# A change to a kernel

A Trainium2 kernel in raw Bass. Each change is traced through the code before it is run; then its result is given, and at the end why.

## The inputs

From the reference program:

~~~python
D_MODEL = 1024
BATCH = 1
SEQ = 128
DEPTH = 1
DEC_BATCH = 1
DEC_SEQ = 512
PAST_LEN = 128
GRID_W = 64
HEAD_DIM = 64
N_HEADS = 8
N_KV_HEADS = 2
ATTN_W = N_HEADS * HEAD_DIM
KV_W = N_KV_HEADS * HEAD_DIM
D_CONV = D_MODEL // 2
MIX_W = ATTN_W + D_CONV
IN_W = ATTN_W + 2 * KV_W + 2 * D_CONV
CONV_WIDTH = 31
CONV_PAD = CONV_WIDTH // 2
Q_BLOCK = 128
ROPE_THETA = 10000.0
ROPE_AXIS_DIM = HEAD_DIM // 2
N_EXPERTS = 16
CAPACITY_FACTOR = 2
D_FF_EXPERT = 1024
EPS = 1e-6
kernel_name = "hybrid_dit_gqa_conformer_ecmoe_step"
_drawn_inputs = setup_inputs
def setup_inputs(seed: int = 0) -> dict:
    key = jax.random.key(seed)
    ks = jax.random.split(key, 24)
    f32 = jnp.float32
    nrm = lambda k, s, sc: jax.random.normal(k, s, f32) * sc
    gain = lambda k, s: 1.0 + 0.05 * jax.random.normal(k, s, f32)
    return {
        "x_prompt": nrm(ks[0], (BATCH, SEQ, D_MODEL), 1.0),
        "x_sample": nrm(ks[1], (DEC_BATCH, DEC_SEQ, D_MODEL), 1.0),
        "c": nrm(ks[2], (DEC_BATCH, D_MODEL), 1.0),
        "c_ctx": nrm(ks[3], (D_MODEL,), 1.0),
        "cache_k": nrm(ks[4], (DEC_BATCH, DEPTH, PAST_LEN, N_KV_HEADS, HEAD_DIM), 1.0),
        "cache_v": nrm(ks[5], (DEC_BATCH, DEPTH, PAST_LEN, N_KV_HEADS, HEAD_DIM), 1.0),
        "w_mod": nrm(ks[6], (DEPTH, D_MODEL, 6 * D_MODEL), 0.5 * D_MODEL ** -0.5),
        "b_mod": nrm(ks[7], (DEPTH, 6 * D_MODEL), 0.01),
        "g_pre_mix": gain(ks[8], (DEPTH, D_MODEL)),
        "g_post_mix": gain(ks[9], (DEPTH, D_MODEL)),
        "g_pre_ffn": gain(ks[10], (DEPTH, D_MODEL)),
        "g_post_ffn": gain(ks[11], (DEPTH, D_MODEL)),
        "w_in": nrm(ks[12], (DEPTH, D_MODEL, IN_W), D_MODEL ** -0.5),
        "q_norm": gain(ks[13], (DEPTH, HEAD_DIM)),
        "k_norm": gain(ks[14], (DEPTH, HEAD_DIM)),
        "conv_w": nrm(ks[15], (DEPTH, CONV_WIDTH, D_CONV), CONV_WIDTH ** -0.5),
        "conv_b": nrm(ks[16], (DEPTH, D_CONV), 0.01),
        "conv_ln_g": gain(ks[17], (DEPTH, D_CONV)),
        "conv_ln_b": nrm(ks[18], (DEPTH, D_CONV), 0.01),
        "w_out": nrm(ks[19], (DEPTH, MIX_W, D_MODEL), MIX_W ** -0.5),
        "w_router": nrm(ks[20], (DEPTH, D_MODEL, N_EXPERTS), D_MODEL ** -0.5),
        "w_gate": nrm(ks[21], (DEPTH, N_EXPERTS, D_MODEL, D_FF_EXPERT), D_MODEL ** -0.5),
        "w_up": nrm(ks[22], (DEPTH, N_EXPERTS, D_MODEL, D_FF_EXPERT), D_MODEL ** -0.5),
        "w_down": nrm(ks[23], (DEPTH, N_EXPERTS, D_FF_EXPERT, D_MODEL), D_FF_EXPERT ** -0.5),
    }
def setup_inputs(seed=0):
    import zlib
    import numpy as np
    out = dict(_drawn_inputs(seed))
    spreads = {}
    factors = {'g_post_ffn': 3.901, 'q_norm': 8.0, 'conv_b': 2.798, 'conv_ln_b': 2.85}
    for name, (base, spread) in spreads.items():
        noise = np.random.default_rng([zlib.crc32(name.encode()), seed]).standard_normal(out[name].shape)
        drawn = base * np.exp(spread * noise) if base else spread * noise
        out[name] = __import__('jax').numpy.asarray(drawn.astype(out[name].dtype))
    for name, factor in factors.items():
        out[name] = (out[name] * factor).astype(out[name].dtype)
    return out
~~~

## The kernel

This version passes the check below. Parts that the changes do not touch are left out, as marked.

~~~python
import numpy as np
import concourse.bass as bass
import concourse.mybir as mybir
P = 128
D = 1024
KC = D // P
NLAT, NCTX = 512, 128
NTOK = NLAT + NCTX
LT = NLAT // P
NT = NTOK // P
HD, NH, NKV = 64, 8, 2
AW, KVW, DC = NH * HD, NKV * HD, 512
CC = DC // P
CD = CC - 2
TAPS, PAD = 31, 15
NE, F = 16, 1024
CL, CP = 2 * NLAT // NE, 2 * NCTX // NE
CS = CL + CP
EPS = 1e-6
PRODS = 3
HALF = 512
MOD_CHUNKS = 6 * KC
RING = 8
PRE = 6
GROUP = 4
UNITS = 6
QR = 32
GS = -(-CS // QR)
CSP = GS * QR
QN = D // (GS + 1)
CU = PAD + NLAT + PAD + NCTX + PAD
CY = NLAT + PAD + NCTX
CTX_Y = NLAT + PAD
TILES = [4, 0, 1, 2, 3]
SCAT0 = 16 * NT
def tok(i):
    return slice(i * P, (i + 1) * P)
def ycols(i):
    return slice(CTX_Y, CTX_Y + P) if i == LT else slice(i * P, (i + 1) * P)
def build(nc, a, outs):
    F32, U32 = mybir.dt.float32, mybir.dt.uint32
    ALU, ACT, AX = mybir.AluOpType, mybir.ActivationFunctionType, mybir.AxisListType
    def sb(name, shape, dt=F32):
        return nc.alloc_sbuf_tensor(name, shape, dt)
    def sem(name):
        return nc.alloc_semaphore(name)
    ring = sb("ring", [P, RING, KC * HALF])
    scratch = ring[:, PRE:RING, :].rearrange("p s n -> p (s n)")
    xn = scratch[:, 0:NT * D].rearrange("p (t d) -> p t d", d=D)
    xjunk = scratch[:, NT * D:(NT + 1) * D]
    at = 0
# ... lines 52 to 66 left out
    kT = sb("kT", [P, NTOK + P])
# ... lines 68 to 80 left out
    mod = sb("mod", [P, MOD_CHUNKS, 2])
    a1 = sb("a1", [P, KC, 2])
    a2 = sb("a2", [P, KC, 2])
# ... lines 84 to 103 left out
    topv = sb("topv", [NE, CS])
    topi = sb("topi", [NE, CS], U32)
# ... lines 106 to 110 left out
    affT = kT[0:NE, 0:NTOK]
# ... lines 112 to 123 left out
    attnT = big[:, 4:8, :]
    flat = big[:].rearrange("p c n -> p (c n)")
    BUF = KC * CSP
    xT = [flat[:, i * BUF:(i + 1) * BUF].rearrange("p (c n) -> p c n", n=CSP) for i in range(2)]
# ... lines 128 to 130 left out
    a2x = flat[:, 5 * BUF:5 * BUF + KC * CS].rearrange("p (c n) -> p c n", n=CS)
    gq = flat[0:NE, 5 * BUF + KC * CS:5 * BUF + KC * CS + GS * P].rearrange("p (r n) -> p r n", n=P)
    assert 5 * BUF + KC * CS + GS * P <= KC * NTOK
    sh2x = v[:].rearrange("p t n -> p (t n)")[:, 0:KC * CS].rearrange("p (c n) -> p c n", n=CS)
# ... lines 135 to 138 left out
    ps = nc.alloc_psum_tensor("ps", [P, 8, 512], F32)
    def two(bank):
        return ps[:, bank:bank + 2, :].rearrange("p b n -> p (b n)")[:, 0:GS * QN]
    PCND = 0
    PB_MOD = 2 * KC
    PG = PB_MOD + MOD_CHUNKS
    PCB = PG + 4 * KC
    PLG, PLB, PROWS = PCB + CC, PCB + 2 * CC, PCB + 3 * CC
    table = nc.dram_tensor("norm_rows", [NTOK, D], F32).ap()
    accum = nc.dram_tensor("expert_sum", [NTOK, D], F32).ap()
# ... lines 149 to 152 left out
    def cols(w, c0, n):
        return w[:, c0:c0 + n].rearrange("(k p) n -> p k n", p=P)
# ... lines 155 to 160 left out
    U_GT, U_A, U_KV, U_Q, U_MOD, U_WO = 4, 5, 6, 7, 8, 16
    NPRE = len(pre_units)
    assert NPRE % PRE == 0
    def slot(s, n=HALF):
        return ring[:, s, 0:KC * (n if n < HALF else HALF)].rearrange("p (k n) -> p k n", n=n)
    landed = [sem(f"landed{s}") for s in range(RING)]
# ... lines 167 to 194 left out
    ln_mm, ln_cen, ln_sq_ok, ln_rs_ok, ln_yn, ln_th, conv_ok = (
        sem(n) for n in ("ln_mm", "ln_cen", "ln_sq_ok", "ln_rs_ok", "ln_yn", "ln_th", "conv_ok"))
# ... lines 197 to 199 left out
    x2T_mm, h2_act, h2_dve, rt_mm, rt_mx, rt_ex, aff_ok, affT_mm, affT_ok = (
        sem(n) for n in ("x2T_mm", "h2_act", "h2_dve", "rt_mm", "rt_mx", "rt_ex", "aff_ok", "affT_mm", "affT_ok"))
# ... lines 202 to 212 left out
    act_step, dve_step, zero_ok = sem("act_step"), sem("dve_step"), sem("zero_ok")
    def stepper(eng, s):
        count = [0]
        def step(ins):
            count[0] += 1
            ins.then_inc(s, 1)
            eng.wait_ge(s, count[0])
        return step
    heads = [(t, i, h) for t, i in enumerate(TILES) for h in range(NH)]
    NU = len(heads)
    BETWEEN = {9: "mod8", 11: "mod9", 13: "mod10", 15: "mod11", 27: "mean", 29: "var", 31: "rstd",
               34: "gain0", 35: "gain1"}
    CONV_AT = range(2, 26, 2)
    LN_SQ_AT = 28
    SILU_AT, GATE_AT = 33, 38
# ... lines 228 to 237 left out
    def _(sp):
        sp.dma_start(prow[0:KC, :], a["c"][0].rearrange("(c p) -> c p", p=P)).then_inc(cond_in, 16)
        sp.dma_start(prow[KC:2 * KC, :], a["c_ctx"].rearrange("(c p) -> c p", p=P)).then_inc(cond_in, 16)
        for n, src in enumerate(pre_units):
# ... lines 242 to 251 left out
            if n == PRE:
# ... lines 253 to 255 left out
                for h in range(NH + NKV):
                    src_ = a["q_norm" if h < NH else "k_norm"]
                    sp.dma_start(gain[:, h * HD:(h + 1) * HD], src_[0:1, :].to_broadcast([P, HD])).then_inc(tab_in, 16)
                sp.dma_start(wr[:], a["w_router"][0].rearrange("(k p) e -> p k e", p=P)).then_inc(wr_in, 16)
                sp.dma_start(pick2, a["pick2"]).then_inc(pick2_in, 16)
            if n >= PRE:
                sp.wait_ge(pre_used, n - PRE + 1)
            sp.dma_start(slot(n % PRE, src.shape[2]), src).then_inc(landed[n % PRE], 16)
        def unit(j, w, e, half):
            src = a[w][0, e].rearrange("(h k p) n -> h p k n", p=P, h=2)[half]
            sp.dma_start(slot(j % RING, D), src).then_inc(landed[j % RING], 16)
        for half in range(2):
            sp.wait_ge(units_used, half + 1)
            unit(half, "w_gate", 0, half)
        def group(b, last):
            for q in range(GROUP):
                e = b * GROUP + q
                n = 2 + UNITS * q
                for w, after in (("w_up", 0), ("w_gate", 1), ("w_down", 0)):
                    if after and last and q == GROUP - 1:
                        continue
                    for half in range(2):
                        sp.wait_ge(units_used, b * (GROUP * UNITS) + (n + 1))
                        unit(n, w, e + after, half)
                        n += 1
# ... lines 281 to 292 left out
    def _(pool):
        step = stepper(pool, pool_step)
# ... lines 295 to 298 left out
        def root(n, src, dst, scale, ready, value, done):
            pool.wait_ge(ready, value)
            tmp = ms[:, n[0]:n[1]]
            step(nc.gpsimd.tensor_scalar(tmp, src, scale, EPS, ALU.mult, ALU.add))
            nc.gpsimd.tensor_tensor(dst, tmp, nhalf[:].to_broadcast([P, n[1] - n[0]]), ALU.pow).then_inc(done, 1)
# ... lines 304 to 314 left out
        def conv(n):
            for k in range(taps[0], min(TAPS, taps[0] + n)):
                pool.wait_ge(prod_ok, k + 1)
                if k > 1:
                    pool.wait_ge(add_ok, k - 1)
                nc.gpsimd.tensor_tensor(y[:, CC - 1, :], y[:, CC - 1, :], taps_out[:, k % PRODS, :], ALU.add).then_inc(add_ok, 1)
            taps[0] = min(TAPS, taps[0] + n)
        taps2 = [1]
        def conv2(n):
            for k in range(taps2[0], min(TAPS, taps2[0] + n)):
                pool.wait_ge(prod2_ok, k + 1)
                if k > 1:
                    pool.wait_ge(add2_ok, k - 1)
                nc.gpsimd.tensor_tensor(y[:, CC - 2, :], y[:, CC - 2, :], taps_out2[:, k % PRODS, :], ALU.add).then_inc(add2_ok, 1)
            taps2[0] = min(TAPS, taps2[0] + n)
# ... lines 330 to 339 left out
        for t in range(NT):
# ... lines 341 to 345 left out
            if t == 3:
                pool.wait_ge(ln_ms, 1)
                nc.gpsimd.tensor_tensor(ln_rs[:], ln_m[:], nhalf[:].to_broadcast([P, NT]), ALU.pow).then_inc(ln_rs_ok, 1)
            pool.wait_ge(rowsum_ok, t + 1)
            if t >= 1:
# ... lines 351 to 353 left out
            nc.gpsimd.tensor_copy(rinv_rep.rearrange("p (h d) -> p h d", d=HD),
                                  rinv[:, t, :].unsqueeze(2).to_broadcast([P, NH, HD])).then_inc(rep_ok, 1)
        for t in range(NT):
            for n, ready, done in ((NT + t, oss_ok, ors_ok), (2 * NT + t, xss_ok, xrs_ok)):
# ... lines 358 to 360 left out
        def gather(q, value, gvalue, first):
            pool.wait_ge(picked, value)
            if not first:
                pool.wait_ge(xgT_mm, gvalue)
            pool.sem_inc(pool_turn, 1)
            nc.gpsimd.indirect_dma_start(
                out=xg[0:CS, q % 2, :], out_offset=None, in_=table,
                in_offset=bass.IndirectOffsetOnAxis(ap=idx_of[q][:, :1], axis=0)).then_inc(gathered[q % 2], 16)
# ... lines 369 to 371 left out
        gather(1, 2, 0, True)
        def group(b, last):
            for q in range(GROUP):
                e = b * GROUP + q
                if not (last and q >= 2):
                    gather((q + 2) % GROUP, e + 3, e + 1, False)
                pool.wait_ge(ye_act, e + 2)
                pool.wait_ge(ye_dve, e * GS + 2 * GS)
                pool.wait_ge(scattered, e * 16 + SCAT0)
                pool.sem_inc(pool_turn, 1)
                nc.gpsimd.indirect_dma_start(
                    out=accum, out_offset=bass.IndirectOffsetOnAxis(ap=idx_of[q][:, :1], axis=0),
                    in_=ys[:, q % 2, :], in_offset=None, compute_op=ALU.add).then_inc(scattered, 16)
# ... lines 385 to 394 left out
    def _(act):
        step = stepper(act, act_step)
# ... lines 397 to 399 left out
        nc.scalar.activation(cond_t[:], pcol[:, 0:2 * KC], ACT.Tanh, scale=0.5).then_inc(cond_tanh, 1)
        def mod_rows(m, bank, dst):
            act.wait_ge(mod_mm, m + 1)
            if m % 4 >= 2:
                act.wait_ge(modrow_mm, m - 1)
            nc.scalar.activation(dst[:, m % 2, :], ps[:, bank, :], ACT.Copy).then_inc(modrow_ok, 1)
        mod_rows(0, 2, modrow_a)
        mod_rows(1, 3, modrow_a)
# ... lines 408 to 414 left out
        for c in range(0, KC, 2):
            act.wait_ge(xT_mm, c + 1)
            nc.scalar.activation(big[:, c, 0:NLAT], ps[:, 4 + c % 4, :], ACT.Identity,
                                 scale=a1[:, c, 0:1], bias=mod[:, c, 0:1]).then_inc(hT_act, 1)
        act.wait_ge(xT_mm, KC + 1)
        for c in range(4):
            nc.scalar.activation(big[:, c, NLAT:NTOK], ps[:, 0, c * P:(c + 1) * P], ACT.Identity,
                                 scale=a1[:, c, 1:2], bias=mod[:, c, 1:2]).then_inc(hT_act, 1)
        for c in range(CC):
            act.wait_ge(glu_mm, c + 1)
# ... lines 425 to 430 left out
        def products(n):
            for k in range(taps[0], min(TAPS, taps[0] + n)):
                if k == 0:
                    nc.scalar.activation(y[:, c3, :], u[:, c3, 0:CY], ACT.Identity, scale=cw[:, 0, c3:c3 + 1],
                                         bias=pcol[:, PCB + c3:PCB + c3 + 1]).then_inc(prod_ok, 1)
                else:
                    if k > PRODS:
                        act.wait_ge(add_ok, k - PRODS)
                    nc.scalar.activation(taps_out[:, k % PRODS, :], u[:, c3, k:k + CY], ACT.Copy,
                                         scale=cw[:, k, c3:c3 + 1]).then_inc(prod_ok, 1)
            taps[0] = min(TAPS, taps[0] + n)
# ... lines 442 to 455 left out
        def copies(t):
# ... lines 457 to 463 left out
            nc.scalar.activation(qk[:, t % 2, 0:AW].rearrange("p (j g d) -> p g j d", g=2, d=HD),
                                 ps[:, 4 + t % 2, :].rearrange("p (g j d) -> p g j d", g=2, d=HD), ACT.Copy).then_inc(qkv_cp, 1)
            nc.scalar.activation(qk[:, t % 2, AW:NTOK], ps[:, 6 + t % 2, 0:KVW], ACT.Copy).then_inc(qkv_cp, 1)
            nc.scalar.activation(v[:, i if i < LT else NT, :], ps[:, 6 + t % 2, KVW:2 * KVW], ACT.Copy).then_inc(qkv_cp, 1)
            act.wait_ge(qkv_cp, 3 * t + 2)
# ... lines 469 to 471 left out
        def transposed(t):
            i = TILES[t]
            act.wait_ge(qkT_mm, 2 * (t + 1))
            nc.scalar.activation(qT[:, :, tok(i)], ps[:, t % 2, :].rearrange("p (j n) -> p j n", n=P), ACT.Copy).then_inc(qkT_cp, 1)
            at = NTOK if i == LT else i * P
            nc.scalar.activation(kT[:, at:at + P], ps[:, 2, 0:P], ACT.Copy).then_inc(qkT_cp, 1)
        for t in range(NT):
            products(4)
            copies(t)
            if t == 1:
                act.wait_ge(rope_ok, 1)
                act.dma_start(new_k[0, 0].rearrange("s h d -> s (h d)"), qk[:, 0, AW:NTOK]).then_inc(new_k_done, 16)
            products(2)
            if t >= 1:
# ... lines 486 to 492 left out
        def g_out(base, n, bank):
            act.wait_ge(g_mm, base + n + 1)
            nc.scalar.activation(gtile[:, n // 2, (n % 2) * 512:(n % 2 + 1) * 512], ps[:, bank, :], ACT.Copy).then_inc(g_ok, 1)
        def exp(n):
            t, i, h = heads[n]
            w = P if i == LT else NTOK
            act.wait_ge(max_ok, n + 1)
            if n < 2:
                act.wait_ge(conv_pool, 1)
            else:
                act.wait_ge(t_mm, n - 1)
            s = s_buf[n]
            step(nc.scalar.activation(prob[:, n % 2, 0:w], ps[:, s:s + 2, :].rearrange("p b n -> p (b n)")[:, 0:w],
                                      ACT.Exp, bias=nmax[:, n:n + 1], accum_out=rsum[:, n:n + 1]))
            act.sem_inc(exp_ok, 1)
        def first_four(n):
            w = P if heads[n][1] == LT else 512
            act.wait_ge(t_mm, n + 1)
            if n >= 4:
                act.wait_ge(pv_mm, (n - 4) // 2 + 1)
            elif n == 0:
                act.wait_ge(qkT_mm, 2 * NT)
            nc.scalar.activation(probT[:, n % 4, 0:w], ps[:, 4, 0:w], ACT.Copy).then_inc(pt_act, 1)
        def sums_out(t):
            act.wait_ge(rinvT_mm, t + 1)
            if t >= 1:
                act.wait_ge(o_norm, t)
            nc.scalar.activation(rinvT, ps[:, 7, :], ACT.Copy).then_inc(rinvT_ok, 1)
        for n in range(NU + 4):
# ... lines 522 to 532 left out
            if n == LN_SQ_AT:
                act.wait_ge(ln_cen, 2)
                nc.scalar.activation(ln_sq[:, :, 0:NLAT], y[:, :, 0:NLAT], ACT.Square).then_inc(ln_sq_ok, 1)
                nc.scalar.activation(ln_sq[:, :, NLAT:NTOK], y[:, :, CTX_Y:CY], ACT.Square).then_inc(ln_sq_ok, 1)
            c = n - SILU_AT
            if 0 <= c < CC:
# ... lines 539 to 547 left out
            if n >= NH + 1 and (n - 1) % NH == 0:
                sums_out((n - 1) // NH - 1)
        def squares(t):
            for half in range(2):
                act.wait_ge(out_mm, 2 * t + half + 1)
                if half == 0 and t >= 2:
                    act.wait_ge(table_in[t % 2], 16 * (t // 2))
                elif half == 0:
                    act.wait_ge(modrow_mm, 12)
                n = NT + t
                dst = (ss, ss2)[half][:, n:n + 1]
                step(nc.scalar.activation(rows[:, t % 2, half * HALF:(half + 1) * HALF], ps[:, 2 * (t % 2) + half, :],
                                          ACT.Square, scale=D ** -0.5, accum_out=dst))
                act.sem_inc(oss_ok, 1)
        def epilogue(t):
            i = TILES[t]
            n = 2 * NT + t
            for half in range(2):
                act.wait_ge(x1_ok, 2 * t + half + 1)
                dst = (ss, ss2)[half][:, n:n + 1]
                step(nc.scalar.activation(rows[:, t % 2, half * HALF:(half + 1) * HALF], x[:, i, half * HALF:(half + 1) * HALF],
                                          ACT.Square, scale=D ** -0.5, accum_out=dst))
                act.sem_inc(xss_ok, 1)
            act.wait_ge(x2T_mm, 2 * t + 1)
            nc.scalar.activation(big[:, 0:4, tok(i)], ps[:, 4, :].rearrange("p (c n) -> p c n", n=P), ACT.Copy).then_inc(h2_act, 1)
            act.wait_ge(xrs_ok, t + 1)
            nc.scalar.activation(rows[:, t % 2, :], x[:, i, :], ACT.Copy, scale=rs[:, n:n + 1]).then_inc(xn2_ok, 1)
            act.wait_ge(xn2_ok, t + 1)
            act.dma_start(table[tok(i), :], rows[:, t % 2, :]).then_inc(table_in[t % 2], 16)
            act.wait_ge(rt_mx, t + 1)
            step(nc.scalar.activation(rt_exp[:, t % 2, :], rlog[:, t % 2, :], ACT.Exp, bias=rt_max[:, t:t + 1],
                                      accum_out=rt_sum[:, t:t + 1]))
            act.sem_inc(rt_ex, 1)
# ... lines 581 to 588 left out
        nc_tanh()
        def group(b, last):
            for q in range(GROUP):
                e = b * GROUP + q
                end = last and q == GROUP - 1
                act.wait_ge(hidT_mm, e + 1)
                hp = ps[:, 6, :].rearrange("p (b n) -> p b n", n=P)
                nc.scalar.activation(hid[:, 0:4, :], hp[:, :, 0:CSP], ACT.Copy).then_inc(hidc_act, 1)
                nc.scalar.activation(hid[:, 6:8, 0:2 * QR].rearrange("p h (r t) -> p r h t", r=2),
                                     hp[:, :, CSP:P].rearrange("p (r h) t -> p r h t", r=2), ACT.Copy).then_inc(hidc_act, 1)
                if not end:
                    act.wait_ge(units_used, e * UNITS + (RING + 6))
# ... lines 601 to 603 left out
                act.wait_ge(scattered, e * 16 + (SCAT0 - 16))
                nc.scalar.activation(ys[:, q % 2, 0:GS * QN], two(4)[0:CS, :], ACT.Copy).then_inc(ye_act, 1)
        with act.Fori(0, NE // GROUP - 1) as b:
            group(b, False)
# ... lines 608 to 619 left out
    def _(pe):
        def used(ins, unit):
            ins.then_inc(units_used if unit >= NPRE - PRE else pre_used, 1)
        def wait_unit(n):
            pe.wait_ge(landed[n % PRE], 16 * (n // PRE + 1))
        def T(out, in_, k=P):
            return nc.tensor.transpose(out, in_, ident[0:k, 0:k])
# ... lines 627 to 629 left out
        def modulate(n, bank):
            unit = n if n < 4 else U_MOD + n - 4
            wait_unit(unit)
            w = slot(unit % PRE)
            for k in range(KC):
                q = 32 * (k % 4)
                ins = nc.tensor.matmul(ps[q:q + 32, bank, :], cond[:, k, :], w[:, k, :], start=(k < 4), stop=(k >= 4))
            ins.then_inc(mod_mm, 1)
            pe.wait_ge(mod_mm, n + 1)
            pe.sem_inc(units_used if unit >= NPRE - PRE else pre_used, 1)
        def mod_columns(n, bank, at, src):
            pe.wait_ge(modrow_ok, n + 1)
            for m in range(4):
                ins = nc.tensor.matmul(ps[:, bank, at + 2 * m:at + 2 * m + 2], src[:, n % 2, m * P:(m + 1) * P], sel[:],
                                       start=True, stop=True)
            ins.then_inc(modrow_mm, 1)
        def latent_xT(c):
            for i in range(LT):
                ins = T(ps[:, 4 + c % 4, tok(i)], xn[:, i, c * P:(c + 1) * P])
            ins.then_inc(xT_mm, 1)
# ... lines 650 to 676 left out
        for m in range(2 * CC):
            unit = U_GT + m // CC
            wait_unit(unit)
            if m >= CC:
                pe.wait_ge(gt_ok, 2 * (m - CC + 1))
# ... lines 682 to 717 left out
        def transpose_qk(t):
            pe.wait_ge(rope_ok, t + 1)
            if t >= 1:
                pe.wait_ge(qkT_cp, 2 * t)
            for j in range(4):
                ins = T(ps[:, t % 2, j * P:(j + 1) * P],
                        qk[:, t % 2, j * P:(j + 1) * P])
            ins.then_inc(qkT_mm, 1)
            T(ps[:, 2, 0:P], qk[:, t % 2, AW:NTOK]).then_inc(qkT_mm, 1)
        for t in range(NT):
            project(t)
# ... lines 729 to 737 left out
        def g_tile(layer, n, bank):
            g, half = n // 2, n % 2
            for c in range(4):
                col = gcol[:, layer, 4 * half + c, g:g + 1]
                ins = T(ps[:, bank, c * P:(c + 1) * P], col.to_broadcast([P, P]))
            ins.then_inc(g_mm, 1)
# ... lines 744 to 771 left out
        def scores(n):
            t, i, h = heads[n]
            free(n)
            s = s_buf[n]
            p0 = HD * (h // 4)
            q = qT[p0:p0 + HD, h % 4, tok(i)]
            if i == LT:
                nc.tensor.matmul(ps[:, s, 0:P], q, kT[p0:p0 + HD, NTOK:NTOK + P], start=True, stop=True).then_inc(s_mm, 1)
            else:
                nc.tensor.matmul(ps[:, s, :], q, kT[p0:p0 + HD, 0:512], start=True, stop=True)
                nc.tensor.matmul(ps[:, s + 1, 0:P], q, kT[p0:p0 + HD, 512:640], start=True, stop=True).then_inc(s_mm, 1)
        def between(what):
            free(what)
# ... lines 785 to 809 left out
        def after(what):
            if what.startswith("mod"):
                mod_columns(int(what[3:]), s_buf[what] + 1, 0, modrow_b)
        def transpose_p(n):
            pe.wait_ge(exp_ok, n + 1)
            if n > 0:
                pe.wait_ge(pt_act, n)
                if n_lat(n):
                    pe.wait_ge(pt_dve, n_lat(n))
            if heads[n][1] == LT:
                T(ps[:, 4, 0:P], prob[:, n % 2, 0:P]).then_inc(t_mm, 1)
                return
            for kc in range(NT):
                ins = T(ps[:, 4 + kc // 4, (kc % 4) * P:(kc % 4 + 1) * P], prob[:, n % 2, kc * P:(kc + 1) * P])
            ins.then_inc(t_mm, 1)
# ... lines 825 to 841 left out
        def transpose_sums(t):
            pe.wait_ge(rep_ok, t + 1)
            if t >= 1:
                pe.wait_ge(rinvT_ok, t)
            for j in range(4):
                ins = T(ps[:, 7, j * P:(j + 1) * P], rinv_rep[:, j * P:(j + 1) * P])
            ins.then_inc(rinvT_mm, 1)
        scores(0)
        for n in range(NU + 3):
            if n + 1 in BETWEEN:
                between(BETWEEN[n + 1])
            if n + 1 < NU:
                scores(n + 1)
            if n + 1 in BETWEEN:
                after(BETWEEN[n + 1])
            if n < NU:
                transpose_p(n)
            if n % 2 == 0 and 2 <= n <= NU:
                values(n // 2 - 1)
            if n >= NH and n % NH == 0:
                transpose_sums(n // NH - 1)
        def out_project(t):
            i = TILES[t]
            s = 2 * (t % 2)
            if t == 0:
                pe.wait_ge(exp_ok, NU)
                pe.wait_ge(o_norm, NT)
            for n in range(2):
                if t >= 2:
                    pe.wait_ge(x1_ok, 2 * (t - 2) + n + 1)
                unit = U_WO + n
                wait_unit(unit)
                w = slot(unit % PRE)
                for k in range(KC):
                    if t == 0 and n == 0 and k == 4:
                        pe.wait_ge(conv_ok, 1)
                    lhs = attnT[:, k, tok(i)] if k < 4 else y[:, k - 4, ycols(i)]
                    ins = nc.tensor.matmul(ps[:, s + n, :], lhs, w[:, k, :], start=(k == 0), stop=(k == KC - 1))
                ins.then_inc(out_mm, 1)
                if t == NT - 1:
                    pe.wait_ge(out_mm, 2 * t + n + 1)
                    pe.sem_inc(units_used, 1 + n * (RING - PRE))
        def route(t):
            i = TILES[t]
            g = 1 if i == LT else 0
            for half in range(2):
                pe.wait_ge(x1_ok, 2 * t + half + 1)
                if t >= 1:
                    pe.wait_ge(h2_act if half == 0 else h2_dve, t)
                elif half == 0:
                    pe.wait_ge(pt_act, NU)
                    pe.wait_ge(pt_dve, NU - NH)
                for c in range(4):
                    ins = T(ps[:, 4 + half, c * P:(c + 1) * P], x[:, i, half * HALF + c * P:half * HALF + (c + 1) * P])
                ins.then_inc(x2T_mm, 1)
            if t == 0:
                pe.wait_ge(wra_ok, 1)
            else:
                pe.wait_ge(rt_mx, t)
            for k in range(KC):
                if k == 0:
                    pe.wait_ge(h2_act, t + 1)
                if k == 4:
                    pe.wait_ge(h2_dve, t + 1)
                ins = nc.tensor.matmul(ps[:, 6, 0:NE], big[:, k, tok(i)], wra[:, g, k, :], start=(k == 0), stop=(k == KC - 1))
            ins.then_inc(rt_mm, 1)
        def transpose_aff(t):
            pe.wait_ge(aff_ok, t + 1)
            if t >= 1:
                pe.wait_ge(affT_ok, t)
            else:
                pe.wait_ge(rinvT_ok, NT)
            T(ps[0:NE, 7, 0:P], aff[:, t % 2, :]).then_inc(affT_mm, 1)
        for t in range(NT):
            out_project(t)
            if t >= 1:
                route(t - 1)
                if t >= 2:
                    transpose_aff(t - 2)
        route(NT - 1)
        transpose_aff(NT - 2)
        transpose_aff(NT - 1)
        pe.wait_ge(h2_act, NT)
        pe.wait_ge(h2_dve, NT)
        for n in range(4):
            g_tile(1, n, 2 + n)
        pe.wait_ge(top_ok, 1)
        T(ps[0:CS, 7, 0:NE], topf[:], NE).then_inc(topT_mm, 1)
        pe.wait_ge(top_ok, 2)
        for r in range(GS):
            ins = T(ps[:, 6, r * NE:(r + 1) * NE], gq[:, r, :], NE)
        ins.then_inc(topT_mm, 1)
        def product(x_, w, half, bank):
            out = two(bank)
            for k in range(4):
                c = 4 * half + k
                for qd, g, lo, n in ((3, 0, 0, QN), (0, 0, 0, 2 * QN), (1, 1, 0, 2 * QN), (3, 1, QN, QN), (2, 2, 0, 2 * QN),
                                     (0, 0, 2 * QN, QN), (3, 2, 2 * QN, QN), (1, 1, 2 * QN, QN), (2, 2, 2 * QN, QN)):
                    src = w[:, k, GS * QN:D] if qd == GS else w[:, k, lo:lo + n]
                    ins = nc.tensor.matmul(out[qd * QR:(qd + 1) * QR, lo:lo + n], x_[:, c, g * QR:(g + 1) * QR], src,
                                           start=(c == 0 and lo % HALF == 0), stop=(c == KC - 1 and not (qd == GS and lo == 0)))
            ins.then_inc(units_used, 1)
        def transpose_x(q, value):
            pe.wait_ge(gathered[q % 2], value)
            for c in range(KC):
                ins = T(ps[:, 6 + c // 4, (c % 4) * CS:(c % 4 + 1) * CS], xg[0:CS, q % 2, c * P:(c + 1) * P], CS)
            ins.then_inc(xgT_mm, 1)
# ... lines 949 to 952 left out
        for half in range(2):
            pe.wait_ge(landed[half], 16 * (NPRE // PRE + 1))
            product(xT[0], slot(half, D), half, 0)
        def group(b, last):
            for q in range(GROUP):
                e = b * GROUP + q
                def unit(n):
                    j = 2 + UNITS * q + n
                    uses = NPRE // PRE if j % RING < PRE else 0
                    pe.wait_ge(landed[j % RING], b * (16 * GROUP * UNITS // RING) + 16 * (uses + j // RING + 1))
                    return slot(j % RING, D)
# ... lines 964 to 988 left out
    def _(dve):
        V = nc.vector
        step = stepper(dve, dve_step)
# ... lines 992 to 1006 left out
        def both(ap):
            return ap.unsqueeze(2).to_broadcast([P, ap.shape[1], 2])
# ... lines 1009 to 1021 left out
        V.tensor_scalar(cw[:].rearrange("p t c -> p (t c)"), ps[:, 3, 0:TAPS * CC], 0.5, None, ALU.mult).then_inc(pcols, 1)
        V.tensor_copy(kT[:, NLAT:NTOK], ps[:, 3, P:2 * P]).then_inc(pcols, 1)
        for c in range(CC):
            dve.wait_ge(glu_mm, CC + c + 1)
# ... lines 1026 to 1033 left out
        def conv(n):
            for k in range(taps[0], min(TAPS, taps[0] + n)):
                for c in range(CD):
                    if k == 0:
                        V.tensor_scalar(y[:, c, :], u[:, c, 0:CY], cw[:, 0, c:c + 1], pcol[:, PCB + c:PCB + c + 1],
                                        ALU.mult, ALU.add).then_inc(conv_dve_step, 1)
                    else:
                        dve.wait_ge(conv_dve_step, CD * (k - 1) + c + 1)
                        V.scalar_tensor_tensor(y[:, c, :], u[:, c, k:k + CY], cw[:, k, c:c + 1], y[:, c, :],
                                               ALU.mult, ALU.add).then_inc(conv_dve_step, 1)
            taps[0] = min(TAPS, taps[0] + n)
# ... lines 1045 to 1048 left out
        NHH = NH + NKV
# ... lines 1050 to 1079 left out
        def head_max(n):
            w = P if heads[n][1] == LT else NTOK
            dve.wait_ge(s_mm, n + 1)
            s = s_buf[n]
            V.tensor_reduce(nmax[:, n:n + 1], ps[:, s:s + 2, :].rearrange("p b n -> p (b n)")[:, 0:w], AX.X, ALU.max,
                            negate=True).then_inc(max_ok, 1)
        def fifth(n):
            if heads[n][1] == LT:
                return
            dve.wait_ge(t_mm, n + 1)
            dve.wait_ge(pv_mm, (n - 4) // 2 + 1)
            V.tensor_copy(probT[:, n % 4, 512:640], ps[:, 5, 0:P]).then_inc(pt_dve, 1)
        def row_sums(t):
            dve.wait_ge(exp_ok, NH * (t + 1))
            V.reciprocal(rinv[:, t, :], rsum[:, t * NH:(t + 1) * NH]).then_inc(rowsum_ok, 1)
        def normalise(t):
            i = TILES[t]
            dve.wait_ge(pv_mm, 4 * (t + 1))
            dve.wait_ge(rinvT_ok, t + 1)
            V.tensor_tensor(attnT[:, :, tok(i)], ps[:, 6, :].rearrange("p (j n) -> p j n", n=P),
                            rinvT.rearrange("p (j n) -> p j n", n=P), ALU.mult).then_inc(o_norm, 1)
        def between(what):
# ... lines 1102 to 1107 left out
            elif what == "mean":
                dve.wait_ge(ln_mm, 1)
                V.tensor_tensor(y[:, :, 0:NLAT], y[:, :, 0:NLAT],
                                ps[:, s, :].unsqueeze(1).to_broadcast([P, CC, NLAT]), ALU.subtract).then_inc(ln_cen, 1)
                V.tensor_tensor(y[:, :, CTX_Y:CY], y[:, :, CTX_Y:CY],
                                ps[:, s + 1, 0:P].unsqueeze(1).to_broadcast([P, CC, NCTX]), ALU.subtract).then_inc(ln_cen, 1)
            elif what == "var":
                dve.wait_ge(ln_mm, 2)
                V.tensor_scalar(ln_m[:], ps[:, s, 0:NT], EPS, None, ALU.add).then_inc(ln_ms, 1)
            elif what == "rstd":
                dve.wait_ge(ln_mm, 3)
                V.tensor_tensor(y[:, :, 0:NLAT], y[:, :, 0:NLAT],
                                ps[:, s, :].unsqueeze(1).to_broadcast([P, CC, NLAT]), ALU.mult).then_inc(ln_yn, 1)
                V.tensor_tensor(y[:, :, CTX_Y:CY], y[:, :, CTX_Y:CY],
                                ps[:, s + 1, 0:P].unsqueeze(1).to_broadcast([P, CC, NCTX]), ALU.mult).then_inc(ln_yn, 1)
        head_max(0)
        for n in range(NU + 3):
# ... lines 1125 to 1136 left out
            if n + 1 == GATE_AT:
                dve.wait_ge(ln_th, CC)
                V.scalar_tensor_tensor(y[:], ln_tanh, 1.0, y[:], ALU.add, ALU.mult).then_inc(conv_ok, 1)
            if n < NU:
                fifth(n)
            if n % NH == NH - 1 and n < NU:
                row_sums(n // NH)
            if n > NH and (n - 1) % NH == 0:
                normalise((n - 1) // NH - 1)
            if n == 17:
                dve.wait_ge(mod_raw, 4)
                step(V.scalar_tensor_tensor(a2[:], mod[:, 32:40, :], 1.0, both(pcol[:, PG + 2 * KC:PG + 3 * KC]), ALU.add, ALU.mult))
                step(V.tensor_tensor(gcol[:, 1], mod[:, 40:48, :], both(pcol[:, PG + 3 * KC:PG + 4 * KC]), ALU.mult))
                for g in range(2):
                    step(V.tensor_tensor(wra[:, g], wr[:], a2[:, :, g:g + 1].to_broadcast([P, KC, NE]), ALU.mult))
                dve.sem_inc(wra_ok, 1)
        def epilogue(t):
            i = TILES[t]
            g = 1 if i == LT else 0
            dve.wait_ge(ors_ok, t + 1)
            if t == 0:
                dve.wait_ge(g_ok, 4)
            for half in range(2):
                cs = slice(half * HALF, (half + 1) * HALF)
                step(V.scalar_tensor_tensor(rows[:, t % 2, cs], ps[:, 2 * (t % 2) + half, :], rs[:, NT + t:NT + t + 1],
                                            gtile[:, g, cs], ALU.mult, ALU.mult))
                V.tensor_tensor(x[:, i, cs], x[:, i, cs], rows[:, t % 2, cs], ALU.add).then_inc(x1_ok, 1)
        def h2(t):
            i = TILES[t]
            g = 1 if i == LT else 0
            dve.wait_ge(x2T_mm, 2 * t + 2)
            V.tensor_copy(big[:, 4:8, tok(i)], ps[:, 5, :].rearrange("p (c n) -> p c n", n=P)).then_inc(h2_dve, 1)
            dve.wait_ge(rt_mm, t + 1)
            dve.wait_ge(xrs_ok, t + 1)
            if t >= 2:
                dve.wait_ge(rt_ex, t - 1)
            step(V.scalar_tensor_tensor(rlog[:, t % 2, :], ps[:, 6, 0:NE], rs[:, 2 * NT + t:2 * NT + t + 1], rbias[:, g, :],
                                        ALU.mult, ALU.add))
            V.tensor_reduce(rt_max[:, t:t + 1], rlog[:, t % 2, :], AX.X, ALU.max, negate=True).then_inc(rt_mx, 1)
            dve.wait_ge(rt_ex, t + 1)
            step(V.reciprocal(rt_inv[:, t:t + 1], rt_sum[:, t:t + 1]))
            if t >= 2:
                dve.wait_ge(affT_mm, t - 1)
            V.tensor_scalar(aff[:, t % 2, :], rt_exp[:, t % 2, :], rt_inv[:, t:t + 1], None, ALU.mult).then_inc(aff_ok, 1)
        def aff_out(t):
            dve.wait_ge(affT_mm, t + 1)
            V.tensor_copy(affT[:, tok(TILES[t])], ps[0:NE, 7, 0:P]).then_inc(affT_ok, 1)
        def top(cols_, at, rounds, tiles):
            dve.wait_ge(affT_ok, tiles)
            w = affT[:, cols_]
            for r in range(rounds):
                o = slice(at + 8 * r, at + 8 * r + 8)
                step(V.max(topv[:, o], w))
                step(V.max_index(topi[:, o], topv[:, o], w))
                if r < rounds - 1:
                    step(V.match_replace(w, topv[:, o], w, -1.0))
        for t in range(NT):
            epilogue(t)
            h2(t)
            if t >= 1:
                aff_out(t - 1)
            if t == 2:
                top(slice(NLAT, NTOK), CL, CP // 8, 1)
        aff_out(NT - 1)
        dve.wait_ge(rt_mm, NT)
        for buf in xT:
            V.memset(buf[:, :, CS:CSP], 0.0)
        V.memset(gq, 0.0)
        for dst, src in ((a2x, a2[:]), (sh2x, mod[:, 24:32, :])):
            step(V.tensor_copy(dst[:, :, 0:CL], src[:, :, 0:1].to_broadcast([P, KC, CL])))
            step(V.tensor_copy(dst[:, :, CL:CS], src[:, :, 1:2].to_broadcast([P, KC, CP])))
        top(slice(0, NLAT), 0, CL // 8, NT)
        step(V.tensor_copy(topf[:, 0:CL], topi[:, 0:CL]))
        step(V.tensor_scalar(topf[:, CL:CS], topi[:, CL:CS], float(NLAT), None, ALU.add))
        dve.sem_inc(top_ok, 1)
        step(V.tensor_copy(gq[:, :, 0:CS], topv[:].unsqueeze(1).to_broadcast([NE, GS, CS])))
        for r in range(GS):
            n = min(QR, CS - r * QR)
            step(V.tensor_copy(gq[:, r, GS * QR:GS * QR + n], topv[:, r * QR:r * QR + n]))
        dve.sem_inc(top_ok, 1)
        dve.wait_ge(topT_mm, 1)
        step(V.tensor_copy(idxT[:], ps[0:CS, 7, 0:NE]))
        def pick_tokens(e, q):
            V.tensor_copy(idx_of[q][:], idxT[:, bass.ds(e, 1)]).then_inc(picked, 1)
        def pick_gates(e, q):
            V.tensor_copy(gate_of[:, q, :].unsqueeze(2), gate3[:, :, bass.ds(e, 1)]).then_inc(gate_at, 1)
        def columns(q, value):
            dve.wait_ge(xgT_mm, value)
            for j in range(2):
                src = ps[:, 6 + j, 0:4 * CS].rearrange("p (c n) -> p c n", n=CS)
                V.tensor_tensor(xT[q % 2][:, 4 * j:4 * j + 4, 0:CS], src, a2x[:, 4 * j:4 * j + 4, :], ALU.mult).then_inc(mul_ok, 1)
            for j in range(2):
                dve.wait_ge(mul_ok, value * 2 + (j - 1))
                V.tensor_tensor(xT[q % 2][:, 4 * j:4 * j + 4, 0:CS], xT[q % 2][:, 4 * j:4 * j + 4, 0:CS],
                                sh2x[:, 4 * j:4 * j + 4, :], ALU.add).then_inc(xTe_ok, 1)
        pick_tokens(0, 0)
        pick_tokens(1, 1)
        dve.wait_ge(topT_mm, 2)
        step(V.tensor_scalar(gate3[:].rearrange("p r e -> p (r e)"), ps[:, 6, 0:GS * NE], 0.5, None, ALU.mult))
        dve.sem_inc(slots_ok, 1)
        pick_gates(0, 0)
        pick_gates(1, 1)
        dve.sem_inc(ye_dve, GS)
        columns(0, 1)
        def silu(value):
            dve.wait_ge(th_ok, value)
            V.scalar_tensor_tensor(act_g, tanh_g, 1.0, two(0), ALU.add, ALU.mult).then_inc(silu_ok, 1)
        silu(1)
        def group(b, last):
            for q in range(GROUP):
                e = b * GROUP + q
                end = last and q == GROUP - 1
                if not (last and q >= 2):
                    dve.wait_ge(scattered, e * 16 + (SCAT0 - 16))
                    pick_tokens(e + 2, (q + 2) % GROUP)
                    pick_gates(e + 2, (q + 2) % GROUP)
                if not end:
                    columns((q + 1) % GROUP, e + 2)
# ... lines 1255 to 1262 left out
                hp = ps[:, 7, 0:2 * P].rearrange("p (b n) -> p b n", n=P)
                V.tensor_copy(hid[:, 4:6, :], hp[:, :, 0:CSP]).then_inc(hidc_dve, 1)
                V.tensor_copy(hid[:, 6:8, 2 * QR:CSP], hp[:, :, CSP:P]).then_inc(hidc_dve, 1)
                if not end:
                    silu(e + 2)
# ... lines 1268 to 1284 left out
_INS = ['x_prompt', 'x_sample', 'c', 'c_ctx', 'cache_k', 'cache_v', 'w_mod', 'b_mod', 'g_pre_mix', 'g_post_mix',
        'g_pre_ffn', 'g_post_ffn', 'w_in', 'q_norm', 'k_norm', 'conv_w', 'conv_b', 'conv_ln_g', 'conv_ln_b',
        'w_out', 'w_router', 'w_gate', 'w_up', 'w_down']
_OUTS = [(1, NCTX, D), (1, NLAT, D), (1, 1, NCTX, NKV, HD), (1, 1, NCTX, NKV, HD)]
# ... lines 1289 to 1295 left out
        at = axis * 2 * half
# ... lines 1297 to 1305 left out
def kernel(**inputs):
    import concourse.bacc as bacc
    from concourse.bass_utils import run_bass_kernel_spmd
    nc = bacc.Bacc("TRN2", target_bir_lowering=False, num_devices=1)
    arrays, aps = {}, {}
    for name, value in [(n, np.ascontiguousarray(inputs[n])) for n in _INS] + list(_constants().items()):
        arrays[f"in_{name}"] = value
        aps[name] = nc.dram_tensor(f"in_{name}", value.shape, mybir.dt.from_np(value.dtype), kind="ExternalInput").ap()
    outs = [nc.dram_tensor(f"out_{i}", shape, mybir.dt.float32, kind="ExternalOutput").ap() for i, shape in enumerate(_OUTS)]
    build(nc, aps, outs)
    r = run_bass_kernel_spmd(nc, [arrays], core_ids=[0])
    return tuple(r.results[0][f"out_{i}"] for i in range(len(_OUTS)))
~~~

## The check

Each version is built for the chip and then run in the instruction-level simulator with its race detector on. The run must end, and the outputs must be finite and agree with the reference within bounds. A version can fail by a data race, a semaphore race, a deadlock, NaN or inf, wrong values, a read of memory that it has not written, or a refusal by the build. The simulator fills memory that was never written with NaN and refuses most reads of bytes that still belong to an earlier tile.

## Change 1, to the kernel above

~~~diff
--- before.py
+++ after.py
@@ -32,6 +32,7 @@
 CY = NLAT + PAD + NCTX
 CTX_Y = NLAT + PAD
 TILES = [4, 0, 1, 2, 3]
+OUT_TILES = [0, 1, 2, 3, 4]
 SCAT0 = 16 * NT
 def tok(i):
     return slice(i * P, (i + 1) * P)
@@ -560,7 +561,7 @@
                                           ACT.Square, scale=D ** -0.5, accum_out=dst))
                 act.sem_inc(oss_ok, 1)
         def epilogue(t):
-            i = TILES[t]
+            i = OUT_TILES[t]
             n = 2 * NT + t
             for half in range(2):
                 act.wait_ge(x1_ok, 2 * t + half + 1)
@@ -861,28 +862,33 @@
             if n >= NH and n % NH == 0:
                 transpose_sums(n // NH - 1)
         def out_project(t):
-            i = TILES[t]
-            s = 2 * (t % 2)
             if t == 0:
                 pe.wait_ge(exp_ok, NU)
                 pe.wait_ge(o_norm, NT)
             for n in range(2):
+                for quarter in range(2):
+                    out_quarter(t, n, quarter)
+        def out_quarter(t, n, quarter):
+            i = OUT_TILES[t]
+            s = 2 * (t % 2)
+            unit = U_WO + n
+            if quarter == 0:
                 if t >= 2:
                     pe.wait_ge(x1_ok, 2 * (t - 2) + n + 1)
-                unit = U_WO + n
                 wait_unit(unit)
-                w = slot(unit % PRE)
-                for k in range(KC):
-                    if t == 0 and n == 0 and k == 4:
-                        pe.wait_ge(conv_ok, 1)
-                    lhs = attnT[:, k, tok(i)] if k < 4 else y[:, k - 4, ycols(i)]
-                    ins = nc.tensor.matmul(ps[:, s + n, :], lhs, w[:, k, :], start=(k == 0), stop=(k == KC - 1))
+            elif t == 0 and n == 0:
+                pe.wait_ge(conv_ok, 1)
+            w = slot(unit % PRE)
+            for k in range(4 * quarter, 4 * quarter + 4):
+                lhs = attnT[:, k, tok(i)] if k < 4 else y[:, k - 4, ycols(i)]
+                ins = nc.tensor.matmul(ps[:, s + n, :], lhs, w[:, k, :], start=(k == 0), stop=(k == KC - 1))
+            if quarter == 1:
                 ins.then_inc(out_mm, 1)
                 if t == NT - 1:
                     pe.wait_ge(out_mm, 2 * t + n + 1)
                     pe.sem_inc(units_used, 1 + n * (RING - PRE))
         def route(t):
-            i = TILES[t]
+            i = OUT_TILES[t]
             g = 1 if i == LT else 0
             for half in range(2):
                 pe.wait_ge(x1_ok, 2 * t + half + 1)
@@ -912,15 +918,22 @@
             else:
                 pe.wait_ge(rinvT_ok, NT)
             T(ps[0:NE, 7, 0:P], aff[:, t % 2, :]).then_inc(affT_mm, 1)
-        for t in range(NT):
+        for t in range(NT - 1):
             out_project(t)
             if t >= 1:
                 route(t - 1)
                 if t >= 2:
                     transpose_aff(t - 2)
-        route(NT - 1)
-        transpose_aff(NT - 2)
-        transpose_aff(NT - 1)
+        last = NT - 1
+        out_quarter(last, 0, 0)
+        out_quarter(last, 0, 1)
+        route(last - 1)
+        transpose_aff(last - 2)
+        out_quarter(last, 1, 0)
+        transpose_aff(last - 1)
+        out_quarter(last, 1, 1)
+        route(last)
+        transpose_aff(last)
         pe.wait_ge(h2_act, NT)
         pe.wait_ge(h2_dve, NT)
         for n in range(4):
@@ -1151,7 +1164,7 @@
                     step(V.tensor_tensor(wra[:, g], wr[:], a2[:, :, g:g + 1].to_broadcast([P, KC, NE]), ALU.mult))
                 dve.sem_inc(wra_ok, 1)
         def epilogue(t):
-            i = TILES[t]
+            i = OUT_TILES[t]
             g = 1 if i == LT else 0
             dve.wait_ge(ors_ok, t + 1)
             if t == 0:
@@ -1162,7 +1175,10 @@
                                             gtile[:, g, cs], ALU.mult, ALU.mult))
                 V.tensor_tensor(x[:, i, cs], x[:, i, cs], rows[:, t % 2, cs], ALU.add).then_inc(x1_ok, 1)
         def h2(t):
-            i = TILES[t]
+            logits(t)
+            affinities(t)
+        def logits(t):
+            i = OUT_TILES[t]
             g = 1 if i == LT else 0
             dve.wait_ge(x2T_mm, 2 * t + 2)
             V.tensor_copy(big[:, 4:8, tok(i)], ps[:, 5, :].rearrange("p (c n) -> p c n", n=P)).then_inc(h2_dve, 1)
@@ -1173,6 +1189,7 @@
             step(V.scalar_tensor_tensor(rlog[:, t % 2, :], ps[:, 6, 0:NE], rs[:, 2 * NT + t:2 * NT + t + 1], rbias[:, g, :],
                                         ALU.mult, ALU.add))
             V.tensor_reduce(rt_max[:, t:t + 1], rlog[:, t % 2, :], AX.X, ALU.max, negate=True).then_inc(rt_mx, 1)
+        def affinities(t):
             dve.wait_ge(rt_ex, t + 1)
             step(V.reciprocal(rt_inv[:, t:t + 1], rt_sum[:, t:t + 1]))
             if t >= 2:
@@ -1180,32 +1197,32 @@
             V.tensor_scalar(aff[:, t % 2, :], rt_exp[:, t % 2, :], rt_inv[:, t:t + 1], None, ALU.mult).then_inc(aff_ok, 1)
         def aff_out(t):
             dve.wait_ge(affT_mm, t + 1)
-            V.tensor_copy(affT[:, tok(TILES[t])], ps[0:NE, 7, 0:P]).then_inc(affT_ok, 1)
-        def top(cols_, at, rounds, tiles):
-            dve.wait_ge(affT_ok, tiles)
+            V.tensor_copy(affT[:, tok(OUT_TILES[t])], ps[0:NE, 7, 0:P]).then_inc(affT_ok, 1)
+        def top(cols_, at, r, rounds):
             w = affT[:, cols_]
-            for r in range(rounds):
-                o = slice(at + 8 * r, at + 8 * r + 8)
-                step(V.max(topv[:, o], w))
-                step(V.max_index(topi[:, o], topv[:, o], w))
-                if r < rounds - 1:
-                    step(V.match_replace(w, topv[:, o], w, -1.0))
-        for t in range(NT):
+            o = slice(at + 8 * r, at + 8 * r + 8)
+            step(V.max(topv[:, o], w))
+            step(V.max_index(topi[:, o], topv[:, o], w))
+            if r < rounds - 1:
+                step(V.match_replace(w, topv[:, o], w, -1.0))
+        for t in range(NT - 1):
             epilogue(t)
             h2(t)
             if t >= 1:
                 aff_out(t - 1)
-            if t == 2:
-                top(slice(NLAT, NTOK), CL, CP // 8, 1)
+        aff_out(NT - 2)
+        for r in range(CL // 8):
+            if r == 2:
+                epilogue(NT - 1)
+            if r == 5:
+                logits(NT - 1)
+            if r == 6:
+                affinities(NT - 1)
+            top(slice(0, NLAT), 0, r, CL // 8)
         aff_out(NT - 1)
-        dve.wait_ge(rt_mm, NT)
-        for buf in xT:
-            V.memset(buf[:, :, CS:CSP], 0.0)
+        for r in range(CP // 8):
+            top(slice(NLAT, NTOK), CL, r, CP // 8)
         V.memset(gq, 0.0)
-        for dst, src in ((a2x, a2[:]), (sh2x, mod[:, 24:32, :])):
-            step(V.tensor_copy(dst[:, :, 0:CL], src[:, :, 0:1].to_broadcast([P, KC, CL])))
-            step(V.tensor_copy(dst[:, :, CL:CS], src[:, :, 1:2].to_broadcast([P, KC, CP])))
-        top(slice(0, NLAT), 0, CL // 8, NT)
         step(V.tensor_copy(topf[:, 0:CL], topi[:, 0:CL]))
         step(V.tensor_scalar(topf[:, CL:CS], topi[:, CL:CS], float(NLAT), None, ALU.add))
         dve.sem_inc(top_ok, 1)
@@ -1236,6 +1253,12 @@
         dve.sem_inc(slots_ok, 1)
         pick_gates(0, 0)
         pick_gates(1, 1)
+        dve.wait_ge(rt_mm, NT)
+        for buf in xT:
+            V.memset(buf[:, :, CS:CSP], 0.0)
+        for dst, src in ((a2x, a2[:]), (sh2x, mod[:, 24:32, :])):
+            step(V.tensor_copy(dst[:, :, 0:CL], src[:, :, 0:1].to_broadcast([P, KC, CL])))
+            step(V.tensor_copy(dst[:, :, CL:CS], src[:, :, 1:2].to_broadcast([P, KC, CP])))
         dve.sem_inc(ye_dve, GS)
         columns(0, 1)
         def silu(value):
~~~

### Trace

1. The diff in order.
 - `OUT_TILES = [0, 1, 2, 3, 4]` is a new constant.
 - ACT `epilogue(t)`, PE `route(t)`, DVE `epilogue`, `logits` and `aff_out` index `x`, `big`, `gtile`, `rbias`, `table` and `affT` through it.
 - PE `out_project` is split into `out_quarter(t, n, quarter)`: banks 0 to 3, `x1_ok`, `conv_ok`, `out_mm`, `units_used`.
 - The PE tail interleaves the quarters of tile 4 with `route(3)`, `transpose_aff(2)` and `transpose_aff(3)`: banks 0, 1, 4 to 7.
 - DVE `h2` is split into `logits` and `affinities`.
 - `top` becomes one round per call, and loses `dve.wait_ge(affT_ok, tiles)`.
 - The DVE tail runs 8 latent rounds around the last tile, then 2 context rounds.
 - The zeroing of `xT` and the filling of `a2x` and `sh2x` move behind `pick_gates(1, 1)`, with the `rt_mm` wait. `memset(gq)` stays early.

2. Tile order. Do all engines agree on tile t? Statistics are indexed by t (`rs[:, NT + t]`, `rt_max[:, t:t + 1]`) and tokens by `i`. Trip 0 is now tile 0 with g = 0, trip 2 is tile 2, and trip 4 is tile 4 with g = 1. `out_quarter` reads `attnT[:, k, tok(i)]` after `o_norm` reaches NT = 5, so every tile is ready at trip 0. `y` is ready by `conv_ok`, waited at t = 0, n = 0, quarter 1, before k = 4. The mapping is consistent.

3. Split projection. For t = 4, s = 0: n = 0 uses bank 0 and n = 1 uses bank 1. `start=(k == 0)` falls in quarter 0 and `stop` at k = 7 in quarter 1. Between quarters (1,0) and (1,1) stands only `transpose_aff(3)`, in bank 7. Does it clear the open group in bank 1? The Trainium skill's PSUM page limits a first matmul's clearing to its own 2 KiB bank, so the group keeps its bits. Bank 0 was read by trip 2's DVE epilogue, and `x1_ok` >= 5 (n = 0) and >= 6 (n = 1) cover that.

4. Ring release. `units_used` rises by 1 after n = 0 and by 1 + 2 = 3 after n = 1, in that order as before, each after its `out_mm` wait (9, then 10). Slots 16 % 6 = 4 and 17 % 6 = 5 are released after their last reads. The release closes on those waits.

5. Deadlock in the tail, PE against DVE.
 - `out_quarter(4,0,*)` needs `x1_ok` 5, from epilogue(2).
 - `route(3)` needs `x1_ok` 8, from epilogue(3) on DVE, then `h2_act` 4 and `h2_dve` 4, and `rt_mx` 3.
 - `transpose_aff(2)` needs `aff_ok` 3 and `affT_ok` 2; `aff_out(1)` stands in DVE trip 2.
 - DVE `affinities(3)` needs `affT_mm` 2, from `transpose_aff(1)`, issued in PE trip 3.
 - DVE `aff_out(2)` needs `affT_mm` 3; it gives `affT_ok` 3.
 - PE `transpose_aff(3)` needs `aff_ok` 4 and `affT_ok` 3, both given. DVE `aff_out(3)` needs `affT_mm` 4.
 - DVE epilogue(4) needs `ors_ok` 5, after `out_mm` 10, and PE reaches that without a further DVE round.
 - PE `route(4)` waits for `x1_ok` 10 and `rt_mx` 4; DVE `logits(4)` waits for `x2T_mm` 10 and `rt_mm` 5; `affinities(4)` waits for `rt_ex` 5 and `affT_mm` 3.
 There is no cycle between these two. The ACT loop that calls `squares` and `epilogue` is left out. If it issued `squares(4)` before `epilogue(3)`, `out_mm` 10 would wait behind `route(3)`, which needs `h2_act` 4. That order is not visible, so no finding rests on it.

6. Columns used by the latent rounds. With OUT_TILES, `aff_out(0..3)` write columns 0:512 of `affT`, and CL // 8 = 8 rounds work on `slice(0, NLAT)`. All four writes are issued before round 0. Context rounds read 512:640, written by `aff_out(4)`. Issue order is right.

7. Is the completion of those writes awaited? The lines on DVE are:
 `V.tensor_copy(affT[:, tok(OUT_TILES[t])], ps[0:NE, 7, 0:P]).then_inc(affT_ok, 1)` for t = 3,
 then, for r = 0, `step(V.max(topv[:, o], w))` with `w = affT[:, 0:512]`.
 `step` issues its instruction first and waits on `dve_step` afterwards, so nothing stands between the copy and the read. The removed `dve.wait_ge(affT_ok, tiles)` was exactly this wait. For t = 0, 1, 2 a later path closes it: `transpose_aff(3)` waits `affT_ok` >= 3 on PE, and DVE waits `affT_mm` >= 4 before `aff_out(3)`. The fourth increment, for columns 384:512, is awaited by no DVE instruction before `V.max` reads them.

8. Could the engine's own order close it? ScalarE and VectorE queues are FIFO, but the Trainium skill's VectorE page says the DRAIN is not a visibility fence and that a same-engine read after write without a semaphore was measured stale in the tail of a tile. The last 128 columns are the tail of what `V.max` reads. A semaphore or an intervening DVE op would remove it; neither is present. Direct dependences elsewhere in the kernel, those behind `conv_dve_step`, `mul_ok` and `step`, carry a wait. This suspicion does not close: the pair is unordered.

9. Second place of the same kind. `aff_out(NT - 1)` writes `affT[:, 512:640]`, and the next DVE instruction is the context round's `V.max` over those columns, again without an `affT_ok` wait. This is a second unordered pair, met later.

10. `gq` is at flat 5·768 + 640 = 4480 up to 4864, inside `big`, which `route(4)` reads. `V.memset(gq, 0.0)` comes after `logits(4)` waited `rt_mm` >= 5, so that read is finished. The following copy into `gq` stands behind two `step` calls.

11. Moved fills. `xT` (flat 0 to 1536), `a2x` (3840 to 4480) and `sh2x` (in `v`) are first read by `columns(0, 1)`, on DVE, after the four `step` calls. `dve.wait_ge(rt_mm, NT)` keeps them behind `route(4)`. `a2x` ends where `gq` starts, so PE's transposes of `gq` are not touched. Within the printed lines this closes.

12. Forecast. The certain fault is the lost `affT_ok` wait: on every schedule the first latent `V.max` reads columns 384:512 of `affT` with nothing ordering it after the DVE copy that wrote them. The context round repeats it. The unseen ACT loop could only add a hang, and the printed lines do not show one. A data race on SBUF is expected as the first failure.

Verdict before the run: it fails with a data race (chance of passing: 5 in 100).

### Result

The version failed with a data race.

~~~text
RaceCondition: Single-core race (core 0)
READ(kT) without proper synchronization with prior op WRITE(kT) which is DVE instruction #269, but this READ is only synchronized with DVE instructions through #268.
Prior Instruction I-5847 : DVE TensorCopy wait:S[affT_mm]>=4 out=[dt.float32@kT_set+384:[[768, 16], [1, 128]]] in=[dt.float32@ps_set+3584:[[4096, 16], [1, 128]]]  update:S[affT_ok]++1
Current Instruction I-5848 : DVE Max out=[dt.float32@topv_set:[[80, 16], [1, 8]]] in=[dt.float32@kT_set:[[768, 16], [1, 512]]]  update:S[dve_step]++1
~~~

## Trying a fix

Step 7 found this fault. The prior write is `aff_out(3)`: `affT_mm` >= 4, `kT` columns 384:512, DVE #269. The `V.max` of latent round 0 reads columns 0:512, synchronized only through #268. Step 9's context pair, columns 512:640, needs the same kind of wait, for `affT_ok` at `NT`.

~~~diff
--- before.py
+++ after.py
@@ -1212,4 +1212,5 @@
                 aff_out(t - 1)
         aff_out(NT - 2)
+        dve.wait_ge(affT_ok, NT - 1)
         for r in range(CL // 8):
             if r == 2:
@@ -1221,4 +1222,5 @@
             top(slice(0, NLAT), 0, r, CL // 8)
         aff_out(NT - 1)
+        dve.wait_ge(affT_ok, NT)
         for r in range(CP // 8):
             top(slice(NLAT, NTOK), CL, r, CP // 8)
~~~

Each `aff_out` adds one to `affT_ok`, so 4 covers columns 0:512 before latent round 0 and 5 covers 512:640 before context round 0. Both increments are issued on DVE ahead of their waits and need no further engine action, so the waits add no cycle. What remains is the left-out ACT loop: `squares(4)` ahead of `epilogue(3)` would hang against `route(3)`. That possibility is the main weight against passing. Chance of passing: 77 in 100.

The patched version passed the check.

The pass bears out the two waits together; neither was run alone, so the context pair's need for its own wait is not proven. It shows no hang from the left-out ACT loop, at which the forecast guessed. The patch cures the reported fault by waiting for the copy's own increment. It gives up only the overlap of each copy's completion with the next `V.max`; the interleaving stays. It was not run on a chip.

## Why change 1 failed

The deciding rule fits the message: a later DVE read counts as ordered only behind DVE instructions whose completion a wait or an explicit drain covers. The Trainium skill's VectorE page agrees that the DRAIN does not make a same-engine read after write safe. In the passing kernel `top` waited for `affT_ok` 1 for the context columns and 5 for the latent ones. On a chip. Harm is unclear: the page's stale tail was measured on a read that starts at the tail, while this Max reaches column 384 late.

The trace in hindsight. Step 7 decided it, by finding the fourth `affT_ok` increment awaited by no DVE instruction; step 8 supplied the rule. Step 9's second pair was never reported by a run, since the patched version waits for both.

One side step is loose and one is false. Step 10 says `gq` lies "inside `big`, which `route(4)` reads": `gq` is flat 4480 to 4864, chunk 7 columns 0 to 383, while `route(4)` reads columns 512 to 639; routes 0 to 2 read those bytes. Step 11 says of `xT` "first read by `columns(0, 1)`": the zeroed columns 80 to 95 are not touched there, since `columns` uses `0:CS`; `product` reads them.

Step 5 left the ACT loop open as unprinted. The patched version ran to its end with that loop and the PE order unchanged, so no hang arose from them in the check.

To carry over. When a helper that began with a wait is split into rounds, check that each first read of freshly copied columns still stands behind a wait or an explicit drain that covers the last copy's completion, even on the same VectorE queue: for instance a wait for the copy's own increment, or for that of a later compute instruction on the same queue. A wait routed through another engine may cover only the earlier copies.
